# A change to a kernel

A Trainium2 kernel in Tile for eight cores. Each change is traced through the code before it is run; then its result is given, and at the end why.

## The inputs

From the reference program:

~~~python
D_MODEL = 1024
BATCH = 1
SEQ = 512
DEPTH = 1
CONV_DIM = 512
CONV_WIDTH = 3
N_HEADS = 16
N_KV_HEADS = 4
HEAD_DIM = 64
GROUP = N_HEADS // N_KV_HEADS
CMP_LEN = 32
CMP_STRIDE = 16
CMP_HIDDEN = 256
SEL_LEN = 64
SEL_TOP = 16
WINDOW = 512
Q_BLOCK = 64
N_NSA_BRANCHES = 3
D_FF = -(-8 * D_MODEL // (3 * 256)) * 256
EPS = 1e-6
Q_COLS = N_HEADS * HEAD_DIM
KV_COLS = N_KV_HEADS * HEAD_DIM
IN_SIZES = (CONV_DIM, CONV_DIM, CONV_DIM, Q_COLS,
            KV_COLS, KV_COLS, KV_COLS, KV_COLS, KV_COLS, KV_COLS,
            N_NSA_BRANCHES * N_HEADS, D_MODEL, D_MODEL)
IN_COLS = sum(IN_SIZES)
kernel_name = "hybrid_shortconv_nsa_gated_merge"
_drawn_inputs = setup_float32
def setup_float32(seed: int = 0) -> dict:
    key = jax.random.key(0)
    ks = jax.random.split(key, 20)
    L = DEPTH
    nrm = lambda k, shape, fan_in: jax.random.normal(k, shape, jnp.float32) * (fan_in ** -0.5)
    gain = lambda k, shape: 1.0 + 0.05 * jax.random.normal(k, shape, jnp.float32)
    return {
        "x": jax.random.normal(ks[0], (BATCH, SEQ, D_MODEL), jnp.float32),
        "w_in": nrm(ks[1], (L, D_MODEL, IN_COLS), D_MODEL),
        "conv_w": nrm(ks[2], (L, CONV_WIDTH, CONV_DIM), CONV_WIDTH),
        "w_conv_out": nrm(ks[3], (L, CONV_DIM, D_MODEL), CONV_DIM),
        "cmp_pos_k": 0.1 * jax.random.normal(ks[4], (L, CMP_LEN, HEAD_DIM), jnp.float32),
        "cmp_w1_k": nrm(ks[5], (L, CMP_LEN * HEAD_DIM, CMP_HIDDEN), CMP_LEN * HEAD_DIM),
        "cmp_w2_k": nrm(ks[6], (L, CMP_HIDDEN, HEAD_DIM), CMP_HIDDEN),
        "cmp_pos_v": 0.1 * jax.random.normal(ks[7], (L, CMP_LEN, HEAD_DIM), jnp.float32),
        "cmp_w1_v": nrm(ks[8], (L, CMP_LEN * HEAD_DIM, CMP_HIDDEN), CMP_LEN * HEAD_DIM),
        "cmp_w2_v": nrm(ks[9], (L, CMP_HIDDEN, HEAD_DIM), CMP_HIDDEN),
        "w_attn_out": nrm(ks[10], (L, Q_COLS, D_MODEL), Q_COLS),
        "w_o": nrm(ks[11], (L, D_MODEL, D_MODEL), D_MODEL),
        "g_mix": gain(ks[12], (L, D_MODEL)),
        "g_ffn": gain(ks[13], (L, D_MODEL)),
        "w_gate": nrm(ks[14], (L, D_MODEL, D_FF), D_MODEL),
        "w_up": nrm(ks[15], (L, D_MODEL, D_FF), D_MODEL),
        "w_down": nrm(ks[16], (L, D_FF, D_MODEL), D_FF),
        "g_final": gain(ks[17], (D_MODEL,)),
    }
def setup_float32(seed=0):
    import zlib
    import numpy as np
    out = dict(_drawn_inputs(seed))
    spreads = {}
    factors = {'cmp_pos_k': 32.685, 'cmp_pos_v': 3.527}
    for name, (base, spread) in spreads.items():
        noise = np.random.default_rng([zlib.crc32(name.encode()), seed]).standard_normal(out[name].shape)
        drawn = base * np.exp(spread * noise) if base else spread * noise
        out[name] = __import__('jax').numpy.asarray(drawn.astype(out[name].dtype))
    for name, factor in factors.items():
        out[name] = (out[name] * factor).astype(out[name].dtype)
    return out
def setup_inputs():
    return {k: jnp.asarray(v).astype(jnp.bfloat16) for k, v in setup_float32(0).items()}
~~~

## The kernel

This version passes the check below.

~~~python
from concourse import mybir
import concourse.bass as bass
from concourse.libnrt import PhysicalAddress, get_dma_mask_from_physical, logical_to_physical_core_id
from concourse.masks import make_identity, make_causal_mask
ACT = mybir.ActivationFunctionType
ALU = mybir.AluOpType
AX = mybir.AxisListType
BF = mybir.dt.bfloat16
F32 = mybir.dt.float32
I32 = mybir.dt.int32
ALL8 = ("core_a", "core_b", "hbm")
G8 = [list(range(8))]
EPS = 1e-6
NEG = -1.0e30
def input_shard_spec():
    return {
        "w_gate": (None, None, ALL8),
        "w_up": (None, None, ALL8),
        "w_down": (None, ALL8, None),
    }
def kernel(tc, ins, outs):
    nc = tc.nc
    out = outs[0]
    x = ins["x"]
    win = ins["w_in"]
    PE, DVE, SC, GP, SP = nc.tensor, nc.vector, nc.scalar, nc.gpsimd, nc.sync
    pid = nc.partition_id()
    kvh = pid // 2
    with tc.sbuf_pool(name="cst", bufs=1) as C, tc.sbuf_pool(name="wk", bufs=2) as W, \
            tc.sbuf_pool(name="tiny", bufs=4) as T, \
            tc.psum_pool(name="p2", bufs=2) as P, tc.psum_pool(name="p1", bufs=1) as P1:
        def bank(tag, shape=(128, 512), dt=F32):
            return (P if tag in ("pp", "s", "st") else P1).tile(list(shape), dt, name="b_" + tag, tag=tag)
        gm = C.tile([8, 128], BF, name="gm")
        gf = C.tile([8, 128], BF, name="gf")
        pos = C.tile([32, 128], BF, name="pos")
        xtt = C.tile([128, 4, 1024], BF, name="xtt", tag="xt")
        xt = [xtt[:, t, :] for t in range(4)]
        SP.dma_start(out=xt[0], in_=x[0, 0:128, :])
        SP.dma_start(out=gm[:], in_=ins["g_mix"][0, :].rearrange("(k p) -> k p", p=128))
        for t in range(1, 4):
            SP.dma_start(out=xt[t], in_=x[0, 128 * t:128 * (t + 1), :])
        def wload(dst, start, n):
            SP.dma_start(out=dst, in_=win[0, :, bass.ds(start, n)].rearrange("(k p) f -> p k f", p=128))
        wq = C.tile([128, 8, 128], BF, name="wq", tag="x_a")
        wkk = C.tile([128, 8, 128], BF, name="wkk", tag="x_b")
        wvg = C.tile([128, 8, 134], BF, name="wvg")
        wg48 = C.tile([128, 8, 48], BF, name="wg48")
        wcv = C.tile([128, 8, 128], BF, name="wcv", tag="x_c")
        wcb = C.tile([128, 8, 128], BF, name="wcb", tag="x_d")
        wh = C.tile([128, 8, 64], BF, name="wh")
        wgc = C.tile([128, 8, 128], BF, name="wgc", tag="x_e")
        wga = C.tile([128, 8, 128], BF, name="wga", tag="x_f")
        w1 = [C.tile([128, 16, 256], BF, name=f"w1{n}", tag=f"w1{n}") for n in "kv"]
        w2 = [C.tile([128, 2, 64], BF, name=f"w2{n}") for n in "kv"]
        wload(wkk[:, :, 0:64], 3072 + kvh * 64, 64)
        wload(wkk[:, :, 64:128], 3584 + kvh * 64, 64)
        wload(wq[:], 1536 + pid * 128, 128)
        wload(wcv[:, :, 0:64], 2560 + kvh * 64, 64)
        wload(wcv[:, :, 64:128], 2816 + kvh * 64, 64)
        wload(wvg[:, :, 0:64], 3328 + kvh * 64, 64)
        wload(wvg[:, :, 64:128], 3840 + kvh * 64, 64)
        wload(wg48[:], 4096, 48)
        SP.dma_start(out=gf[:], in_=ins["g_ffn"][0, :].rearrange("(k p) -> k p", p=128))
        SP.dma_start(out=pos[0:16, :], in_=ins["cmp_pos_k"][0].rearrange("(j p) d -> j (p d)", p=2))
        SP.dma_start(out=pos[16:32, :], in_=ins["cmp_pos_v"][0].rearrange("(j p) d -> j (p d)", p=2))
        wload(wh[:], 1024 + pid * 64, 64)
        for i, n in enumerate("kv"):
            SP.dma_start(out=w1[i][:], in_=ins[f"cmp_w1_{n}"][0].rearrange("(j q) f -> q j f", q=128))
            SP.dma_start(out=w2[i][:], in_=ins[f"cmp_w2_{n}"][0].rearrange("(j q) f -> q j f", q=128))
        wload(wcb[:, :, 0:64], 512 + pid * 64, 64)
        wload(wcb[:, :, 64:128], 0 + pid * 64, 64)
        cw = C.tile([64, 3], BF, name="cw")
        with nc.allow_non_contiguous_dma(reason="192 values"):
            SP.dma_start(out=cw[:], in_=ins["conv_w"][0, :, bass.ds(pid * 64, 64)].rearrange("k c -> c k"))
        wload(wgc[:], 4144 + pid * 128, 128)
        wload(wga[:], 5168 + pid * 128, 128)
        wco = C.tile([64, 8, 1024], BF, name="wco")
        SP.dma_start(out=wco[:], in_=ins["w_conv_out"][0].rearrange("(r p) f -> p r f", p=64))
        xo = C.tile([128, 512], BF, name="xo")
        xr = x[0].rearrange("(t s a) f -> t s a f", s=8, a=16)
        for hf in range(2):
            for t in range(4):
                SP.dma_start(out=xo[64 * hf + 16 * t:64 * hf + 16 * t + 16, :],
                             in_=xr[t, bass.ds(pid, 1), :, 512 * hf:512 * hf + 512].rearrange("s a f -> (s a) f"))
        wao = C.tile([128, 8, 1024], BF, name="wao")
        wo = C.tile([128, 8, 1024], BF, name="wo")
        for hf in range(2):
            SP.dma_start(out=wao[:, 4 * hf:4 * hf + 4, :], in_=ins["w_attn_out"][0, 512 * hf:512 * hf + 512, :].rearrange("(r p) f -> p r f", p=128))
        for hf in range(2):
            SP.dma_start(out=wo[:, 4 * hf:4 * hf + 4, :], in_=ins["w_o"][0, 512 * hf:512 * hf + 512, :].rearrange("(r p) f -> p r f", p=128))
        wg = C.tile([128, 8, 352], BF, name="wg")
        wu = C.tile([128, 8, 352], BF, name="wu")
        wd = C.tile([128, 3, 1024], BF, name="wd")
        gfin = C.tile([128, 256], BF, name="gfin")
        idn = C.tile([128, 128], BF, name="idn")
        make_identity(nc, idn[:])
        warm = C.tile([128, 1], F32, name="warm")
        epst = C.tile([128, 1], F32, name="epst")
        DVE.memset(epst[:], EPS)
        SC.activation(warm[:], epst[:], ACT.Sqrt)
        onesf = C.tile([128, 128], F32, name="onesf")
        DVE.memset(onesf[:], 1.0 / 1024)
        cm = C.tile([128, 128], BF, name="cm")
        make_causal_mask(nc, cm[:], mask_val=NEG)
        cmT = C.tile([128, 128], BF, name="cmT")
        GP.memset(cmT[:], 0.0)
        GP.affine_select(out=cmT[:], in_=cmT[:], compare_op=ALU.is_ge, fill=NEG, base=0, pattern=[[1, 128]], channel_multiplier=-1)
        kaug = [C.tile([66, 512], BF, name=f"kaug{b}") for b in range(2)]
        qaug = [C.tile([66, 512], BF, name=f"qaug{h}") for h in range(2)]
        for b in range(2):
            GP.memset(kaug[b][64:66, :], 0.0)
            GP.affine_select(out=kaug[b][64:66, :], in_=kaug[b][64:66, :], compare_op=ALU.not_equal, fill=1.0,
                             base=-b, pattern=[[0, 512]], channel_multiplier=1)
        vaug = C.tile([128, 2, 4, 65], BF, name="vaug")
        GP.memset(vaug[:], 1.0)
        mc = C.tile([128, 4, 32], F32, name="mc")
        GP.memset(mc[:], 0.0)
        GP.affine_select(out=mc[:], in_=mc[:], compare_op=ALU.is_ge, fill=NEG, base=-31, pattern=[[128, 4], [-16, 32]], channel_multiplier=1)
        vcb = C.tile([64, 128], BF, name="vcb")
        GP.memset(vcb[:], 0.0)
        upad = C.tile([64, 514], BF, name="upad")
        GP.memset(upad[:, 0:2], 0.0)
        quad = C.tile([128, 4, 32], F32, name="quad")
        pairf = C.tile([128, 64], F32, name="pairf")
        def periodic(ap, period, value):
            GP.memset(ap, 0.0)
            for o in range(0, 128, period):
                GP.affine_select(out=ap, in_=ap, compare_op=ALU.not_equal, fill=value, base=-o,
                                 pattern=[[0, n] for n in ap.shape[1:-1]] + [[-1, period]], channel_multiplier=1)
        gmT = C.tile([128, 8], F32, name="gmT")
        gfT = C.tile([128, 8], F32, name="gfT")
        posT = C.tile([128, 32], BF, name="posT")
        nT = C.tile([128, 8, 512], BF, name="nT", tag="big0")
        oT = C.tile([128, 8, 64], BF, name="oT")
        bcv = C.tile([64, 8, 64], BF, name="bcv")
        Gc = C.tile([128, 8, 64], BF, name="Gc")
        Ga = C.tile([128, 8, 64], BF, name="Ga")
        oA = C.tile([128, 8, 64], BF, name="oA")
        bA = C.tile([64, 8, 64], BF, name="bA")
        GcA = C.tile([128, 8, 64], BF, name="GcA")
        GaA = C.tile([128, 8, 64], BF, name="GaA")
        perm = lambda ap: ap.rearrange("p (t s a) -> p t s a", t=4, s=8)
        own = lambda ap: ap.rearrange("p s (t a) -> p t s a", t=4)
        with tc.manual_schedule(engines={mybir.EngineType.PE, mybir.EngineType.DVE, mybir.EngineType.Activation}):
            dum = bank("o")
            def spin(n):
                for _ in range(n):
                    PE.matmul(dum[:, 0:128], lhsT=idn[:], rhs=idn[:], start=True, stop=True)
            spin(14)
            ss = C.tile([128, 4], F32, name="ss")
            pg = bank("m", (128, 64), BF)
            for t in range(4):
                jk = W.tile([128, 1024], BF, name="jk", bufs=1)
                SC.activation(jk[:], xt[t], ACT.Square, accum_out=ss[:, t:t + 1])
                pt = bank("pp" if t % 2 else "s", (128, 8, 128), BF)
                for k in range(8):
                    PE.transpose(pt[:, k, :], xt[t][:, 128 * k:128 * k + 128], idn[:])
                if t == 0:
                    PE.transpose(pg[:, 0:8], gm[:], idn[0:8, 0:8])
                    DVE.tensor_copy(gmT[:], pg[:, 0:8])
                cut = 5 if t == 3 else 8
                DVE.tensor_tensor(nT[:, 0:cut, 128 * t:128 * t + 128], pt[:, 0:cut], gmT[:, 0:cut].unsqueeze(2).to_broadcast([128, cut, 128]), op=ALU.mult)
                for k in range(cut, 8):
                    SC.activation(nT[:, k, 128 * t:128 * t + 128], pt[:, k, :], ACT.Copy, scale=gmT[:, k:k + 1])
                spin(3)
            rv = C.tile([128, 4], F32, name="rv")
            rh = C.tile([128, 4], F32, name="rh")
            SC.activation(rv[:], ss[:], ACT.Sqrt, scale=1.0 / 1024, bias=epst[:])
            DVE.reciprocal(rv[:], rv[:])
            DVE.tensor_scalar(rh[:], rv[:], 0.5, None, op0=ALU.mult)
            SC.activation(warm[:], rh[:, 0:1], ACT.Exp)
            dg = C.tile([128, 4, 128], F32, name="dg", tag="f0")
            for t in range(4):
                DVE.tensor_scalar(dg[:, t], idn[:], rv[:, t:t + 1], 1024.0, op0=ALU.mult, op1=ALU.mult)
            def proj(w, m):
                ps = bank("pp")
                for k in range(8):
                    PE.matmul(ps[0:m, :], lhsT=w[:, k, :], rhs=nT[:, k, :], start=(k == 0), stop=(k == 7))
                return ps
            def mul(out, a, b):
                DVE.tensor_tensor(out, a, b, op=ALU.mult)
            R = C.tile([128, 512], F32, name="R")
            pkk = proj(wkk, 128)
            pR = bank("o")
            for t in range(4):
                PE.matmul(pR[:, 128 * t:128 * t + 128], lhsT=onesf[:], rhs=dg[:, t], start=True, stop=True)
            SC.copy(R[:], pR[:])
            mul(kaug[0][0:64, :], pkk[0:64, :], R[0:64, :])
            mul(kaug[1][0:64, :], pkk[64:128, :], R[64:128, :])
            pq = proj(wq, 128)
            mul(qaug[0][0:64, :], pq[0:64, :], R[0:64, :])
            mul(qaug[1][0:64, :], pq[64:128, :], R[64:128, :])
            periodic(quad[:], 32, 1.0 / 1024)
            periodic(pairf[:], 64, 1.0)
            msum = C.tile([128, 2, 32], BF, name="msum")
            GP.memset(msum[:], 0.0)
            for t in range(2):
                for r in range(8):
                    GP.affine_select(out=msum[:, t, 16 * t:16 * t + 16], in_=msum[:, t, 16 * t:16 * t + 16], compare_op=ALU.not_equal, fill=1.0,
                                     base=-16 * r, pattern=[[-1, 16]], channel_multiplier=1)
            R2 = C.tile([64, 512], F32, name="R2")
            GP.tensor_tensor(R2[:], R[0:64, :], R[0:64, :], op=ALU.mult)
            blk = [C.tile([128, 16, 32], BF, name=f"blk{n}") for n in "kv"]
            gat = C.tile([128, 4, 6], F32, name="gat")
            negm = [C.tile([128, 4, 2], BF, name=f"negm{h}") for h in range(2)]
            osum = C.tile([128, 4, 128], F32, name="osum")
            osb = C.tile([128, 4, 128], BF, name="osb")
            obc = C.tile([128, 4, 2, 64], F32, name="obc")
            kcm = C.tile([64, 32], BF, name="kcm")
            ge = C.tile([128, 4, 32], BF, name="ge")
            z = C.tile([128, 4, 32], F32, name="z")
            pce = C.tile([128, 4, 2, 32], BF, name="pce")
            ic = C.tile([128, 4, 2], F32, name="ic")
            def stage_cv():
                ps = bank("pp")
                for k in range(8):
                    PE.matmul(ps[:], lhsT=wcv[:, k, :], rhs=nT[:, k, :], start=(k == 0), stop=(k == 7))
                    yield
                cvt = C.tile([128, 512], BF, name="cvt")
                mul(cvt[:], ps[:], R[:])
                for i in range(2):
                    src = cvt[64 * i:64 * i + 64, :]
                    for p in range(2):
                        for jj in range(2):
                            ap = src[:, 16 * jj:16 * jj + 496].rearrange("d (n j p) -> d j n p", j=8, p=2)[:, :, :, p]
                            GP.tensor_copy(blk[i][64 * p:64 * p + 64, 8 * jj:8 * jj + 8, 0:31], ap)
            def stage_v():
                DVE.tensor_copy(wvg[:, :, 128:134].rearrange("p k (b h) -> p k b h", h=2),
                                wg48[:].rearrange("p k (b h) -> p k b h", h=16)[:, :, :, bass.ds(2 * pid, 2)])
                for t2 in range(2):
                    pv = bank("m", (128, 2, 134))
                    for t in range(2):
                        for k in range(8):
                            tt = 2 * t2 + t
                            PE.matmul(pv[:, t, :], lhsT=nT[:, k, 128 * tt:128 * tt + 128], rhs=wvg[:, k, :], start=(k == 0), stop=(k == 7))
                            if k % 4 == 3:
                                yield
                    for t in range(2):
                        tt = 2 * t2 + t
                        SC.activation(vaug[:, :, tt, 0:64], pv[:, t, 0:128].rearrange("p (b d) -> p b d", b=2), ACT.Copy, scale=rv[:, tt:tt + 1])
                        SC.activation(gat[:, tt, :], pv[:, t, 128:134], ACT.Tanh, scale=rh[:, tt:tt + 1])
                DVE.tensor_scalar(gat[:], gat[:], 0.5, 0.5, op0=ALU.mult, op1=ALU.add)
            hs = C.tile([64, 512], BF, name="hs")
            bs = C.tile([64, 512], BF, name="bs")
            u0 = C.tile([64, 512], F32, name="u0")
            def stage_h():
                ph = bank("pp")
                for k in range(8):
                    PE.matmul(ph[0:64, :], lhsT=wh[:, k, :], rhs=nT[:, k, :], start=(k == 0), stop=(k == 7))
                    yield
                SC.copy(hs[:], ph[0:64, :])
            def stage_conv():
                pc = bank("pp")
                for k in range(8):
                    PE.matmul(pc[:], lhsT=wcb[:, k, :], rhs=nT[:, k, :], start=(k == 0), stop=(k == 7))
                    yield
                cwf = C.tile([64, 3], F32, name="cwf")
                GP.tensor_copy(cwf[:], cw[:])
                mul(u0[:], pc[0:64, :], hs[:])
                mul(bs[:], pc[64:128, :], R[64:128, :])
                GP.tensor_tensor(upad[:, 2:514], u0[:], R2[:], op=ALU.mult)
                cv = C.tile([64, 512], F32, name="cv")
                DVE.tensor_scalar(cv[:], upad[:, 0:512], cwf[:, 0:1], None, op0=ALU.mult)
                DVE.scalar_tensor_tensor(u0[:], in0=upad[:, 1:513], scalar=cwf[:, 1:2], in1=cv[:], op0=ALU.mult, op1=ALU.add)
                DVE.scalar_tensor_tensor(cv[:], in0=upad[:, 2:514], scalar=cwf[:, 2:3], in1=u0[:], op0=ALU.mult, op1=ALU.add)
                GP.tensor_tensor(own(bcv[:]), perm(cv[:]), perm(bs[:]), op=ALU.mult)
            def stage_gate(w, dst, eng):
                ps = bank("pp")
                for k in range(8):
                    PE.matmul(ps[:], lhsT=w[:, k, :], rhs=nT[:, k, :], start=(k == 0), stop=(k == 7))
                    yield
                tg = W.tile([128, 512], F32, name="tg")
                mul(tg[:], ps[:], R[:])
                SC.activation(tg[:], tg[:], ACT.Tanh, scale=0.5)
                eng.tensor_scalar(own(dst[:]), perm(tg[:]), 0.5, 0.5, op0=ALU.mult, op1=ALU.add)
            def stage_pos():
                pg2 = bank("m", (128, 64), BF)
                PE.transpose(pg2[:, 0:8], gf[:], idn[0:8, 0:8])
                PE.transpose(pg2[:, 32:64], pos[:], idn[0:32, 0:32])
                DVE.tensor_copy(gfT[:], pg2[:, 0:8])
                DVE.tensor_copy(posT[:], pg2[:, 32:64])
                for i in range(2):
                    GP.tensor_copy(blk[i][:, :, 31:32], posT[:, 16 * i:16 * i + 16].unsqueeze(2))
                yield
            def stage_hid(i):
                pc = bank("m", (128, 2, 32))
                for hc in range(2):
                    for j in range(16):
                        PE.matmul(pc[:, hc, :], lhsT=w1[i][:, j, 128 * hc:128 * hc + 128], rhs=blk[i][:, j, :], start=(j == 0), stop=(j == 15))
                        if j % 8 == 7:
                            yield
                pcb = T.tile([128, 2], F32, name="pcb")
                DVE.tensor_copy(pcb[:], pc[:, :, 31])
                DVE.tensor_tensor(z[:, 2 * i:2 * i + 2, :], pc[:], pcb[:].unsqueeze(2).to_broadcast([128, 2, 32]), op=ALU.add)
            def stage_gelu():
                z2 = C.tile([128, 4, 32], F32, name="z2")
                mul(z2[:], z[:], z[:])
                DVE.tensor_scalar(z2[:], z2[:], 0.044715, 1.0, op0=ALU.mult, op1=ALU.add)
                mul(z2[:], z2[:], z[:])
                th = C.tile([128, 4, 32], F32, name="th")
                SC.activation(th[:], z2[:], ACT.Tanh, scale=0.7978845608028654)
                DVE.scalar_tensor_tensor(ge[:], in0=th[:], scalar=1.0, in1=z[:], op0=ALU.add, op1=ALU.mult)
                ge2 = C.tile([128, 2, 2, 32], BF, name="ge2")
                for d in range(2):
                    GP.tensor_copy(ge2[:, :, d, :], ge[:, 2:4, :])
                yield
                yield
                yield
                pk = bank("m", (64, 128))
                for hc in range(2):
                    PE.matmul(pk[:, 0:32], lhsT=w2[0][:, hc, :], rhs=ge[:, hc, :], start=(hc == 0), stop=(hc == 1))
                for hc in range(2):
                    PE.matmul(pk[:, 64:128], lhsT=ge2[:, hc, :, :].rearrange("p a b -> p (a b)"), rhs=w2[1][:, hc, :], start=(hc == 0), stop=(hc == 1))
                DVE.tensor_scalar(kcm[:], pk[:, 0:32], 0.5, None, op0=ALU.mult)
                SC.activation(vcb[0:32, 0:64], pk[0:32, 64:128], ACT.Copy, scale=0.5)
                SC.activation(vcb[32:64, 64:128], pk[32:64, 64:128], ACT.Copy, scale=0.5)
            def stage_cscore():
                sc = bank("m", (128, 4, 2, 32))
                for t in range(4):
                    for h in range(2):
                        PE.matmul(sc[:, t, h, :], lhsT=qaug[h][0:64, 128 * t:128 * t + 128], rhs=kcm[:], start=True, stop=True)
                sm = C.tile([128, 4, 2, 32], F32, name="sm")
                DVE.tensor_tensor(sm[:], sc[:], mc[:].unsqueeze(2).to_broadcast([128, 4, 2, 32]), op=ALU.add)
                mx = C.tile([128, 4, 2], F32, name="mxc")
                DVE.tensor_reduce(mx[:], sm[:], axis=AX.X, op=ALU.max)
                DVE.tensor_scalar(mx[:], mx[:], -1.0e20, None, op0=ALU.max)
                DVE.tensor_tensor(sm[:], sm[:], mx[:].unsqueeze(3).to_broadcast([128, 4, 2, 32]), op=ALU.subtract)
                SC.activation(pce[:], sm[:], ACT.Exp, scale=0.125)
                dc = C.tile([128, 4, 2], F32, name="dc")
                DVE.tensor_reduce(dc[:], pce[:], axis=AX.X, op=ALU.add)
                DVE.tensor_scalar(ic[:], dc[:], 1e-30, None, op0=ALU.max)
                DVE.reciprocal(ic[:], ic[:])
                mul(ic[:], ic[:], gat[:, :, 0:2])
                yield
            def stage_cout():
                pct = bank("m", (64, 512), BF)
                for t in range(4):
                    PE.transpose(pct[:, 128 * t:128 * t + 128], pce[:, t].rearrange("p h n -> p (h n)"), idn[:])
                pcs = C.tile([64, 512], BF, name="pcs")
                SC.copy(pcs[:], pct[:])
                yield
                yield
                yield
                oc = bank("m", (128, 4, 2, 64))
                for t in range(4):
                    PE.matmul(oc[:, t].rearrange("p h d -> p (h d)"), lhsT=pcs[:, 128 * t:128 * t + 128], rhs=vcb[:], start=True, stop=True)
                mul(obc[:], oc[:], ic[:].unsqueeze(3).to_broadcast([128, 4, 2, 64]))
                yield
            def both(a, b):
                a, b = iter(a), iter(b)
                live = [a, b]
                while live:
                    for g in list(live):
                        try:
                            next(g)
                        except StopIteration:
                            live.remove(g)
                            continue
                        yield
            def chain(*gs):
                for g in gs:
                    yield from g
            work = chain(stage_cv(), stage_v(), stage_pos(), stage_h(), stage_hid(0), stage_hid(1),
                         both(stage_conv(), chain(stage_gelu(), stage_cscore())),
                         both(stage_gate(wgc, Gc, GP), stage_cout()))
            def fill(n):
                for _ in range(n):
                    next(work, None)
            def row_max(h, nf):
                mt = T.tile([128, 4, 2], F32, name="mt")
                for t in range(4):
                    n = 128 * (t + 1)
                    nb = 2 if t < 2 else 1
                    for b0 in range(0, 2, nb):
                        s = bank("s", (128, nb, 512 // nb))
                        for bi in range(nb):
                            PE.matmul(s[:, bi, 0:n], lhsT=qaug[h][0:64, n - 128:n], rhs=kaug[b0 + bi][0:64, 0:n], start=True, stop=False)
                            PE.matmul(s[:, bi, n - 128:n], lhsT=idn[:], rhs=cm[:], start=False, stop=True)
                        DVE.tensor_reduce(mt[:, t, b0:b0 + nb], s[:, :, 0:n], axis=AX.X, op=ALU.max)
                        fill(nf)
                DVE.tensor_scalar(negm[h][:], mt[:], -1.0, None, op0=ALU.mult)
            def put_max(h):
                nm = bank("m", (66, 512), BF)
                for t in range(4):
                    PE.transpose(nm[64:66, 128 * t:128 * t + 128], negm[h][:, t, :], idn[:])
                SC.copy(qaug[h][64:66, :], nm[64:66, :])
            def scores(h, b, fills):
                pts = []
                for j in range(4):
                    st = bank("st")
                    n = 512 - 128 * j
                    PE.matmul(st[:, 0:n], lhsT=kaug[b][:, 128 * j:128 * j + 128], rhs=qaug[h][:, 128 * j:512], start=True, stop=False)
                    PE.matmul(st[:, 0:128], lhsT=idn[:], rhs=cmT[:], start=False, stop=True)
                    pt = W.tile([128, 512], BF, name=f"pt{j}")
                    SC.activation(pt[:, 0:n], st[:, 0:n], ACT.Exp, scale=0.125)
                    pts.append(pt)
                    fill(fills[j])
                return pts
            def weigh(h, b, pts):
                o = bank("o", (128, 4, 65))
                for t in range(4):
                    for j in range(t + 1):
                        PE.matmul(o[:, t, :], lhsT=pts[j][:, 128 * (t - j):128 * (t - j) + 128], rhs=vaug[:, b, j, :], start=(j == 0), stop=(j == t))
                ir = T.tile([128, 4], F32, name="ir")
                DVE.tensor_scalar(ir[:], o[:, :, 64], 1e-30, None, op0=ALU.max)
                DVE.reciprocal(ir[:], ir[:])
                mul(ir[:], ir[:], gat[:, :, 2 * (b + 1) + h])
                irb = ir[:].unsqueeze(2).to_broadcast([128, 4, 64])
                hsl = slice(64 * h, 64 * h + 64)
                if b == 0:
                    mul(osum[:, :, hsl], o[:, :, 0:64], irb)
                else:
                    GP.tensor_tensor(osum[:, :, hsl], osum[:, :, hsl], obc[:, :, h, :], op=ALU.add)
                    ob = W.tile([128, 4, 64], F32, name="ob")
                    mul(ob[:], o[:, :, 0:64], irb)
                    DVE.tensor_tensor(osb[:, :, hsl], osum[:, :, hsl], ob[:], op=ALU.add)
            fill(4)
            row_max(0, 1)
            row_max(1, 2)
            put_max(0)
            p00 = scores(0, 0, (1, 3, 2, 2))
            p01 = scores(0, 1, (1, 3, 2, 2))
            put_max(1)
            weigh(0, 0, p00)
            p10 = scores(1, 0, (1, 3, 2, 2))
            weigh(1, 0, p10)
            p11 = scores(1, 1, (1, 3, 2, 2))
            fill(100)
            weigh(0, 1, p01)
            weigh(1, 1, p11)
            work = stage_gate(wga, Ga, DVE)
            fill(8)
            pot = bank("m", (128, 512), BF)
            for t in range(4):
                PE.transpose(pot[:, 128 * t:128 * t + 128], osb[:, t, :], idn[:])
            DVE.tensor_copy(own(oT[:]), perm(pot[:]))
            fill(100)
            with tc.collective(replica_groups=G8, shared_outs=[bA[:], GcA[:], oA[:], GaA[:]], sems=4) as cc:
                pairs = ((bA, bcv), (GcA, Gc), (oA, oT), (GaA, Ga))
                inc = [cc.remote_dma_broadcast_einops(d[:], s[:], remote_sem=cc.sems[i], rearrange="R p S f -> S p R f")
                       for i, (d, s) in enumerate(pairs)]
                for i, (d, s) in enumerate(pairs):
                    cc.wait_inc(cc.sems[i], inc[i], acquire=[d[:]])
            DVE.tensor_copy(wg[0:1, 0, 0:1], oT[0:1, 0, 0:1])
            SP.dma_start(out=wg[:], in_=ins["w_gate"][0].rearrange("(k p) f -> p k f", p=128))
            SP.dma_start(out=wu[:], in_=ins["w_up"][0].rearrange("(k p) f -> p k f", p=128))
            SP.dma_start(out=wd[:, 0:2, :], in_=ins["w_down"][0, 0:256, :].rearrange("(k p) f -> p k f", p=128))
            SP.dma_start(out=wd[0:96, 2, :], in_=ins["w_down"][0, 256:352, :])
            for fq in range(4):
                SP.dma_start(out=gfin[32 * fq:32 * fq + 32, :], in_=ins["g_final"][256 * fq:256 * fq + 256].partition_broadcast(32))
            xoT = C.tile([128, 2, 4, 64], BF, name="xoT")
            pxo = bank("pp", (128, 4, 2, 64), BF)
            for c in range(4):
                PE.transpose(pxo[:, c].rearrange("p h i -> p (h i)"), xo[:, 128 * c:128 * c + 128], idn[:])
            DVE.tensor_copy(xoT[:].rearrange("p h c i -> p c h i"), pxo[:])
            yc = bank("pp", (128, 8, 64))
            for c in range(8):
                for r in range(8):
                    PE.matmul(yc[:, c, :], lhsT=wco[:, r, 128 * c:128 * c + 128], rhs=bA[:, r, :], start=(r == 0), stop=(r == 7))
            m1 = C.tile([128, 8, 64], F32, name="m1", tag="x_a")
            mul(m1[:], yc[:], GcA[:])
            phT = [bank("st", (128, 4, 64)) for _ in range(2)]
            for hf in range(2):
                PE.matmul(phT[hf][:].rearrange("p c i -> p (c i)"), lhsT=idn[:], rhs=xoT[:, hf].rearrange("p c i -> p (c i)"), start=True, stop=False)
            mix = C.tile([128, 8, 64], BF, name="mix")
            m2 = C.tile([128, 8, 64], F32, name="m2", tag="x_b")
            for ch in range(2):
                ya = bank("s", (128, 4, 64))
                cs = slice(4 * ch, 4 * ch + 4)
                for c in range(4):
                    for r in range(8):
                        col = 128 * (4 * ch + c)
                        PE.matmul(ya[:, c, :], lhsT=wao[:, r, col:col + 128], rhs=oA[:, r, :], start=(r == 0), stop=(r == 7))
                mul(m2[:, cs, :], ya[:], GaA[:, cs, :])
                DVE.tensor_tensor(mix[:, cs, :], m1[:, cs, :], m2[:, cs, :], op=ALU.add)
            for kh, hf in ((0, 0), (0, 1), (1, 0), (1, 1)):
                for c in range(4):
                    for k in range(4 * kh, 4 * kh + 4):
                        col = 512 * hf + 128 * c
                        PE.matmul(phT[hf][:, c, :], lhsT=wo[:, k, col:col + 128], rhs=mix[:, k, :], start=False, stop=(k == 7 and c == 3))
            gh = [C.tile([128, 4, 64], BF, name=f"gh{i}") for i in range(2)]
            N2 = [C.tile([128, 4, 8, 64], BF, name=f"N2{i}", tag="w1" + "kv"[i]) for i in range(2)]
            rr = C.tile([128, 64], F32, name="rr")
            RR = C.tile([128, 8, 64], F32, name="RR", tag="x_c")
            for hf in range(2):
                mul(gh[hf][:], phT[hf][:], gfT[:, 4 * hf:4 * hf + 4].unsqueeze(2).to_broadcast([128, 4, 64]))
            ph = bank("pp")
            for k in range(8):
                for hf in range(2):
                    PE.matmul(ph[64 * hf:64 * hf + 64, :], lhsT=mix[:, k, :], rhs=wo[:, k, 512 * hf:512 * hf + 512], start=(k == 0), stop=(k == 7))
            h32 = C.tile([128, 512], F32, name="h32", tag="x_d")
            DVE.tensor_tensor(h32[:], ph[:], xo[:], op=ALU.add)
            jk2 = C.tile([128, 512], BF, name="jk2")
            ssh = C.tile([128, 1], F32, name="ssh")
            SC.activation(jk2[:], h32[:], ACT.Square, accum_out=ssh[:])
            SC.activation(warm[:], ssh[:], ACT.Sqrt)
            dsq = C.tile([128, 64], F32, name="dsq")
            DVE.tensor_scalar(dsq[:], pairf[:], ssh[:], None, op0=ALU.mult)
            hb = C.tile([128, 512], BF, name="hb")
            SC.copy(hb[:], h32[:])
            hlo = C.tile([128, 512], BF, name="hlo")
            GP.tensor_tensor(hlo[:], h32[:], hb[:], op=ALU.subtract)
            act = C.tile([128, 3, 512], BF, name="act")
            Dtt = C.tile([128, 2, 2, 1024], BF, name="Dtt", tag="xt")
            RS = [C.tile([128, 2, 1024], BF, name=f"RS{i}") for i in range(2)]
            FA = C.tile([128, 2, 8, 256], BF, name="FA", tag="big0")
            FO = [C.tile([128, 256], BF, name=f"FO{i}") for i in range(2)]
            GP.memset(FA[:], 0.0)
            gps = [bank("pp"), bank("pp"), bank("s"), bank("s"), bank("st"), bank("st")]
            ms = (128, 128, 96)
            def gate_up(kh, j, g):
                w = wu if g else wg
                for k in range(4):
                    PE.matmul(gps[2 * j + g][0:ms[j], :], lhsT=w[:, 4 * kh + k, 128 * j:128 * j + ms[j]],
                              rhs=N2[kh][:, k].rearrange("p r i -> p (r i)"), start=(kh == 0 and k == 0), stop=(kh == 1 and k == 3))
            with tc.collective(replica_groups=G8, shared_outs=[N2[0][:], N2[1][:], RR[:]], sems=3) as cc:
                i0 = [cc.remote_dma_broadcast_einops(N2[hf][:], gh[hf][:], remote_sem=cc.sems[hf], repeat="R p c f -> S p c R f")
                      for hf in range(2)]
                for hf in range(2):
                    cc.wait_inc(cc.sems[hf], i0[hf], acquire=[N2[hf][:]])
                gate_up(0, 0, 0)
                gate_up(0, 0, 1)
                pss = bank("m", (128, 64))
                PE.matmul(pss[:], lhsT=onesf[:], rhs=dsq[:], start=True, stop=True)
                SC.activation(rr[:], pss[:], ACT.Sqrt, bias=epst[:])
                DVE.reciprocal(rr[:], rr[:])
                SC.activation(warm[:], rr[:, 0:1], ACT.Silu)
                i2 = cc.remote_dma_broadcast_einops(RR[:], rr[:], remote_sem=cc.sems[2], repeat="R p f -> S p R f")
                cc.wait_inc(cc.sems[2], i2, acquire=[RR[:]])
            for j, g in ((1, 0), (1, 1), (2, 0), (2, 1)):
                gate_up(0, j, g)
            psf = [bank("m", (128, 256)), bank("o", (128, 256))]
            for p in range(2):
                for i, src in enumerate((hb, hlo)):
                    for fq in range(4):
                        c0 = 64 * (fq // 2) + 32 * p
                        PE.matmul(psf[p][32 * fq:32 * fq + 32, :], lhsT=idn[:, c0:c0 + 32], rhs=src[:, 256 * (fq % 2):256 * (fq % 2) + 256],
                                  start=(i == 0), stop=False)
            pr = lambda ap: ap.rearrange("p (s t a) -> p s t a", s=8, t=4)
            for j in range(3):
                m = ms[j]
                gate_up(1, j, 0)
                sg = W.tile([128, 512], F32, name="sg")
                sr = W.tile([128, 512], F32, name="sr")
                RRf = RR[0:m].rearrange("p r i -> p (r i)")
                mul(sg[0:m, :], gps[2 * j][0:m, :], RRf)
                SC.activation(sr[0:m, :], sg[0:m, :], ACT.Silu)
                mul(sg[0:m, :], sr[0:m, :], RRf)
                gate_up(1, j, 1)
                mul(act[0:m, j, :].rearrange("p (t s a) -> p s t a", t=4, s=8), pr(sg[0:m, :]), pr(gps[2 * j + 1][0:m, :]))
            tags = ["pp", "pp", "s", "s", "st", "st", "pp", "pp"]
            for p in range(2):
                grp = [(t, hf, bank(tags[4 * p + 2 * t + hf])) for t in range(2) for hf in range(2)]
                for js in ((0, 1), (2,)):
                    for t, hf, pd in grp:
                        for j in js:
                            tt = 2 * p + t
                            PE.matmul(pd[:], lhsT=act[0:ms[j], j, 128 * tt:128 * tt + 128], rhs=wd[0:ms[j], j, 512 * hf:512 * hf + 512], start=(j == 0), stop=(j == 2))
                for t, hf, pd in grp:
                    (SC.copy if hf else DVE.tensor_copy)(Dtt[:, p, t, 512 * hf:512 * hf + 512], pd[:])
            SC.activation(warm[:], Dtt[:, 1, 1, 1023:1024], ACT.Square)
            SC.activation(warm[:], epst[:], ACT.Sqrt)
            orr = out[0].rearrange("(t r a) f -> t a r f", t=4, r=8)
            def finish(p):
                for t in range(2):
                    for fq in range(4):
                        PE.matmul(psf[p][32 * fq:32 * fq + 32, :], lhsT=msum[:, t, :], rhs=RS[p][:, t, 256 * fq:256 * fq + 256], start=False, stop=(t == 1))
                ssf = T.tile([128, 1], F32, name="ssf")
                SC.activation(jk2[:, 0:256], psf[p][:], ACT.Square, accum_out=ssf[:])
                psr = bank("st", (128, 1))
                PE.matmul(psr[:], lhsT=quad[:].rearrange("p c i -> p (c i)"), rhs=ssf[:], start=True, stop=True)
                rf = T.tile([128, 1], F32, name="rf")
                SC.activation(rf[:], psr[:], ACT.Sqrt, bias=epst[:])
                DVE.reciprocal(rf[:], rf[:])
                DVE.scalar_tensor_tensor(FO[p][:], in0=psf[p][:], scalar=rf[:], in1=gfin[:], op0=ALU.mult, op1=ALU.mult)
            with tc.collective(replica_groups=G8, shared_outs=[RS[0][:], RS[1][:], FA[:]], sems=4) as cc:
                i0 = [cc.remote_dma_broadcast_einops(RS[p][:], Dtt[:, p], remote_sem=cc.sems[p], rearrange="R (S a) t f -> S (R a) t f")
                      for p in range(2)]
                for p in range(2):
                    cc.wait_inc(cc.sems[p], i0[p], acquire=[RS[p][:]])
                for p in range(2):
                    finish(p)
                    for arm in tc.SwitchCoreId([mybir.EngineType.Pool]):
                        me = arm.logical % 8
                        phys = [logical_to_physical_core_id(arm.logical - me + r, arm.node_id_4 & 1, trn_type="TRN2") for r in range(8)]
                        masks = [get_dma_mask_from_physical(c, phys[0]) for c in phys]
                        pa = PhysicalAddress.from_phys(phys[0])
                        cc.remote_dma(FA[:, p, me, :], FO[p][:], remote_sem=cc.sems[2 + p], pid=pa.pnc, routing_id=pa.rid, dma_engine_mask=masks[me])
                        if me == 0:
                            cc.wait_inc(cc.sems[2 + p], sum(bin(m).count("1") for m in masks), acquire=[FA[:, p]])
            for p in range(2):
                for t in range(2):
                    for fq in range(4):
                        p0 = 32 * fq + 16 * t
                        eng = SP if fq % 2 else SC
                        eng.dma_start(out=orr[2 * p + t, :, :, 256 * fq:256 * fq + 256], in_=FA[p0:p0 + 16, p, :, :])
~~~

## The check

Each version is built for the chip and then run in the instruction-level simulator with its race detector on. The run must end, and the outputs must be finite and agree with the reference within bounds. A version can fail by a data race, a semaphore race, a deadlock, NaN or inf, wrong values, a read of memory that it has not written, or a refusal by the build. The simulator fills memory that was never written with NaN and refuses most reads of bytes that still belong to an earlier tile. Tile gives a tile its slot at its first write; tiles of one tag take their slots in the order in which the code first writes them, while other ready work may be reordered; a deadlock over slots is found when the kernel is built.

## Change 1, to the kernel above

~~~diff
--- before.py
+++ after.py
@@ -36,9 +36,8 @@
         pos = C.tile([32, 128], BF, name="pos")
         xtt = C.tile([128, 4, 1024], BF, name="xtt", tag="xt")
         xt = [xtt[:, t, :] for t in range(4)]
-        SP.dma_start(out=xt[0], in_=x[0, 0:128, :])
         SP.dma_start(out=gm[:], in_=ins["g_mix"][0, :].rearrange("(k p) -> k p", p=128))
-        for t in range(1, 4):
+        for t in range(4):
             SP.dma_start(out=xt[t], in_=x[0, 128 * t:128 * (t + 1), :])
         def wload(dst, start, n):
             SP.dma_start(out=dst, in_=win[0, :, bass.ds(start, n)].rearrange("(k p) f -> p k f", p=128))
@@ -101,6 +100,8 @@
         SC.activation(warm[:], epst[:], ACT.Sqrt)
         onesf = C.tile([128, 128], F32, name="onesf")
         DVE.memset(onesf[:], 1.0 / 1024)
+        one1 = C.tile([1, 1], F32, name="one1")
+        DVE.memset(one1[:], 1.0)
         cm = C.tile([128, 128], BF, name="cm")
         make_causal_mask(nc, cm[:], mask_val=NEG)
         cmT = C.tile([128, 128], BF, name="cmT")
@@ -147,23 +148,22 @@
             def spin(n):
                 for _ in range(n):
                     PE.matmul(dum[:, 0:128], lhsT=idn[:], rhs=idn[:], start=True, stop=True)
-            spin(14)
+            spin(8)
             ss = C.tile([128, 4], F32, name="ss")
             pg = bank("m", (128, 64), BF)
+            PE.transpose(pg[:, 0:8], gm[:], idn[0:8, 0:8])
+            DVE.tensor_copy(gmT[:], pg[:, 0:8])
             for t in range(4):
                 jk = W.tile([128, 1024], BF, name="jk", bufs=1)
                 SC.activation(jk[:], xt[t], ACT.Square, accum_out=ss[:, t:t + 1])
                 pt = bank("pp" if t % 2 else "s", (128, 8, 128), BF)
                 for k in range(8):
                     PE.transpose(pt[:, k, :], xt[t][:, 128 * k:128 * k + 128], idn[:])
-                if t == 0:
-                    PE.transpose(pg[:, 0:8], gm[:], idn[0:8, 0:8])
-                    DVE.tensor_copy(gmT[:], pg[:, 0:8])
                 cut = 5 if t == 3 else 8
                 DVE.tensor_tensor(nT[:, 0:cut, 128 * t:128 * t + 128], pt[:, 0:cut], gmT[:, 0:cut].unsqueeze(2).to_broadcast([128, cut, 128]), op=ALU.mult)
                 for k in range(cut, 8):
                     SC.activation(nT[:, k, 128 * t:128 * t + 128], pt[:, k, :], ACT.Copy, scale=gmT[:, k:k + 1])
-                spin(3)
+                spin(3 if t < 3 else 12)
             rv = C.tile([128, 4], F32, name="rv")
             rh = C.tile([128, 4], F32, name="rh")
             SC.activation(rv[:], ss[:], ACT.Sqrt, scale=1.0 / 1024, bias=epst[:])
@@ -181,16 +181,21 @@
             def mul(out, a, b):
                 DVE.tensor_tensor(out, a, b, op=ALU.mult)
             R = C.tile([128, 512], F32, name="R")
-            pkk = proj(wkk, 128)
+            pkk = bank("pp")
             pR = bank("o")
-            for t in range(4):
-                PE.matmul(pR[:, 128 * t:128 * t + 128], lhsT=onesf[:], rhs=dg[:, t], start=True, stop=True)
+            for k in range(8):
+                PE.matmul(pkk[:], lhsT=wkk[:, k, :], rhs=nT[:, k, :], start=(k == 0), stop=(k == 7))
+                if k == 4:
+                    for t in range(4):
+                        PE.matmul(pR[:, 128 * t:128 * t + 128], lhsT=onesf[:], rhs=dg[:, t], start=True, stop=True)
             SC.copy(R[:], pR[:])
             mul(kaug[0][0:64, :], pkk[0:64, :], R[0:64, :])
             mul(kaug[1][0:64, :], pkk[64:128, :], R[64:128, :])
             pq = proj(wq, 128)
             mul(qaug[0][0:64, :], pq[0:64, :], R[0:64, :])
             mul(qaug[1][0:64, :], pq[64:128, :], R[64:128, :])
+            DVE.tensor_copy(wvg[:, :, 128:134].rearrange("p k (b h) -> p k b h", h=2),
+                            wg48[:].rearrange("p k (b h) -> p k b h", h=16)[:, :, :, bass.ds(2 * pid, 2)])
             periodic(quad[:], 32, 1.0 / 1024)
             periodic(pairf[:], 64, 1.0)
             msum = C.tile([128, 2, 32], BF, name="msum")
@@ -224,10 +229,8 @@
                     for p in range(2):
                         for jj in range(2):
                             ap = src[:, 16 * jj:16 * jj + 496].rearrange("d (n j p) -> d j n p", j=8, p=2)[:, :, :, p]
-                            GP.tensor_copy(blk[i][64 * p:64 * p + 64, 8 * jj:8 * jj + 8, 0:31], ap)
+                            (SC.copy if jj and i == 0 else GP.tensor_copy)(blk[i][64 * p:64 * p + 64, 8 * jj:8 * jj + 8, 0:31], ap)
             def stage_v():
-                DVE.tensor_copy(wvg[:, :, 128:134].rearrange("p k (b h) -> p k b h", h=2),
-                                wg48[:].rearrange("p k (b h) -> p k b h", h=16)[:, :, :, bass.ds(2 * pid, 2)])
                 for t2 in range(2):
                     pv = bank("m", (128, 2, 134))
                     for t in range(2):
@@ -367,7 +370,7 @@
             def fill(n):
                 for _ in range(n):
                     next(work, None)
-            def row_max(h, nf):
+            def row_max(h, nf, hook=None):
                 mt = T.tile([128, 4, 2], F32, name="mt")
                 for t in range(4):
                     n = 128 * (t + 1)
@@ -379,9 +382,11 @@
                             PE.matmul(s[:, bi, n - 128:n], lhsT=idn[:], rhs=cm[:], start=False, stop=True)
                         DVE.tensor_reduce(mt[:, t, b0:b0 + nb], s[:, :, 0:n], axis=AX.X, op=ALU.max)
                         fill(nf)
+                    if t == 1 and hook:
+                        hook()
                 DVE.tensor_scalar(negm[h][:], mt[:], -1.0, None, op0=ALU.mult)
             def put_max(h):
-                nm = bank("m", (66, 512), BF)
+                nm = bank("o", (66, 512), BF)
                 for t in range(4):
                     PE.transpose(nm[64:66, 128 * t:128 * t + 128], negm[h][:, t, :], idn[:])
                 SC.copy(qaug[h][64:66, :], nm[64:66, :])
@@ -411,23 +416,23 @@
                 if b == 0:
                     mul(osum[:, :, hsl], o[:, :, 0:64], irb)
                 else:
-                    GP.tensor_tensor(osum[:, :, hsl], osum[:, :, hsl], obc[:, :, h, :], op=ALU.add)
                     ob = W.tile([128, 4, 64], F32, name="ob")
                     mul(ob[:], o[:, :, 0:64], irb)
-                    DVE.tensor_tensor(osb[:, :, hsl], osum[:, :, hsl], ob[:], op=ALU.add)
-            fill(4)
+                    DVE.tensor_tensor((osb if h else osum)[:, :, hsl], osum[:, :, hsl], ob[:], op=ALU.add)
+            fill(8)
             row_max(0, 1)
-            row_max(1, 2)
-            put_max(0)
+            row_max(1, 2, lambda: put_max(0))
             p00 = scores(0, 0, (1, 3, 2, 2))
+            put_max(1)
             p01 = scores(0, 1, (1, 3, 2, 2))
-            put_max(1)
             weigh(0, 0, p00)
             p10 = scores(1, 0, (1, 3, 2, 2))
+            weigh(0, 1, p01)
+            p11 = scores(1, 1, (1, 3, 2, 2))
             weigh(1, 0, p10)
-            p11 = scores(1, 1, (1, 3, 2, 2))
             fill(100)
-            weigh(0, 1, p01)
+            GP.tensor_tensor(osum[:, :, 64:128], osum[:, :, 64:128], obc[:, :, 1, :], op=ALU.add)
+            GP.tensor_tensor(osb[:, :, 0:64], osum[:, :, 0:64], obc[:, :, 0, :], op=ALU.add)
             weigh(1, 1, p11)
             work = stage_gate(wga, Ga, DVE)
             fill(8)
@@ -530,6 +535,13 @@
                 cc.wait_inc(cc.sems[2], i2, acquire=[RR[:]])
             for j, g in ((1, 0), (1, 1), (2, 0), (2, 1)):
                 gate_up(0, j, g)
+            rrow = C.tile([1, 512], F32, name="rrow")
+            GP.tensor_copy(rrow[:].rearrange("p (t r a) -> p t r a", t=4, r=8), RR[0:1].rearrange("p r (t a) -> p t r a", t=4))
+            prt = bank("m", (128, 4))
+            for t in range(4):
+                PE.matmul(prt[:, t:t + 1], lhsT=rrow[:, 128 * t:128 * t + 128], rhs=one1[:], start=True, stop=True)
+            rtok = C.tile([128, 4], F32, name="rtok")
+            DVE.tensor_copy(rtok[:], prt[:])
             psf = [bank("m", (128, 256)), bank("o", (128, 256))]
             for p in range(2):
                 for i, src in enumerate((hb, hlo)):
@@ -542,11 +554,9 @@
                 m = ms[j]
                 gate_up(1, j, 0)
                 sg = W.tile([128, 512], F32, name="sg")
-                sr = W.tile([128, 512], F32, name="sr")
                 RRf = RR[0:m].rearrange("p r i -> p (r i)")
                 mul(sg[0:m, :], gps[2 * j][0:m, :], RRf)
-                SC.activation(sr[0:m, :], sg[0:m, :], ACT.Silu)
-                mul(sg[0:m, :], sr[0:m, :], RRf)
+                SC.activation(sg[0:m, :], sg[0:m, :], ACT.Silu)
                 gate_up(1, j, 1)
                 mul(act[0:m, j, :].rearrange("p (t s a) -> p s t a", t=4, s=8), pr(sg[0:m, :]), pr(gps[2 * j + 1][0:m, :]))
             tags = ["pp", "pp", "s", "s", "st", "st", "pp", "pp"]
@@ -558,7 +568,11 @@
                             tt = 2 * p + t
                             PE.matmul(pd[:], lhsT=act[0:ms[j], j, 128 * tt:128 * tt + 128], rhs=wd[0:ms[j], j, 512 * hf:512 * hf + 512], start=(j == 0), stop=(j == 2))
                 for t, hf, pd in grp:
-                    (SC.copy if hf else DVE.tensor_copy)(Dtt[:, p, t, 512 * hf:512 * hf + 512], pd[:])
+                    dst, sc1 = Dtt[:, p, t, 512 * hf:512 * hf + 512], rtok[:, 2 * p + t:2 * p + t + 1]
+                    if hf:
+                        SC.activation(dst, pd[:], ACT.Copy, scale=sc1)
+                    else:
+                        DVE.tensor_scalar(dst, pd[:], sc1, None, op0=ALU.mult)
             SC.activation(warm[:], Dtt[:, 1, 1, 1023:1024], ACT.Square)
             SC.activation(warm[:], epst[:], ACT.Sqrt)
             orr = out[0].rearrange("(t r a) f -> t a r f", t=4, r=8)
~~~

### Trace

1. The hunks, in order.
 - Load order: `gm` is now fetched before all four `xt[t]`.
 - New `one1` [1,1] F32, set by DVE.
 - `spin(8)`. The `gm` transpose into `pg` (tag `m`) moves ahead of the t loop, and the last spin is 12.
 - `pkk` is opened by hand (tag `pp`), with the four `pR` matmuls (tag `o`) inserted after k=4.
 - The `wvg[:, :, 128:134]` copy moves from `stage_v` to just after the `qaug` writes.
 - Two of the `blk[0]` copies go to ScalarE.
 - `row_max` gains `hook`. `put_max` moves from tag `m` to tag `o`.
 - `weigh` adds `obc` no longer; two GP adds after `fill(100)` do it. The attention calls are reordered and `fill(4)` becomes `fill(8)`.
 - New `rrow`, `prt` (tag `m`) and `rtok`. `sr` is removed, and `Dtt` is scaled by `rtok`.

2. Start of the schedule. `pg` is written by `PE.transpose(pg[:, 0:8], gm[:], idn[0:8, 0:8])`, whose operands come from the `gm` DMA and `make_identity`. DVE copies it to `gmT` before the first `nT` multiply, which is now later in the code. `dum` and `pg` have different tags, so different banks. The spin counts only repeat a matmul into `dum[:, 0:128]`, which nobody reads. Closed.

3. `pkk` and `pR`. Does the `start=True` of `pR` clear the bits of the half-done `pkk` sum? The Trainium skill's PSUM page confines the clearing to the 2 KiB bank of the output, by quadrant. `pkk` is in `pp` and `pR` in `o`, so k=5..7 still add. Does PE wait on something behind it? `pR` needs `dg`, which needs `rv` and `ss`; all stand before `pkk` on DVE and ScalarE, and none reads `pkk`. Tag `o` was held by `dum`, whose last write precedes. Closed.

4. `wvg` copy. It reads `wg48`, filled by `wload(wg48[:], 4096, 48)`, with the same DVE register slice as before. Columns 128:134 are written before `stage_v`'s first matmul, which can run no earlier than the ninth `next`. Columns 0:128 come from two other loads. Closed.

5. `blk` copies. For i=0, jj=1, ScalarE reads `cvt[0:64, 16:512]` as [64, 8, 31] and writes `blk[0][64p:64p+64, 8:16, 0:31]`. GP writes 0:8 for the same p, so the two are disjoint; column 31 comes from `stage_pos`. The source stays in 64 rows, and the destination starts at partition 0 or 64 through dim 0. ScalarE waits on the `cvt` multiply traced just before. Closed.

6. Progress of `work`. Yields: cv 8 (1–8), v 8 (9–16), pos 17, h 18–25, hid0 26–29, hid1 30–33, the first `both` has 8+4=12 (34–45), the second has 8+4=12 (46–57). `fill(8)` stops at the last cv yield. `row_max(0,1)` has 1+1+2+2=6 fills, reaching 14. `row_max(1,2)` at t=1 reaches 18, the hook runs there, and it ends at 26. Each `scores` adds 8: 34, 42, 50, 58.
 Is `gat` written before `weigh(0, 0, p00)`? `stage_v` finishes on `next` 17, and that weigh comes after 42. `vaug` likewise. Closed.

7. Tag `o` with one slot. The sequence is `dum`, `pR`, `nm` for head 0, `nm` for head 1, then weigh 00, 01, 10, 11, and later `psf[1]`. `nm` is released by `SC.copy(qaug[h][64:66, :], nm[64:66, :])`. Can PE stall for ever on it? `put_max(0)` at the hook needs `negm[0]`, written at the end of `row_max(0)`, and its copy stands on ScalarE ahead of `scores(0,0)`. `put_max(1)` needs `negm[1]`, written at the end of `row_max(1)`, and the slot that the first `nm` gave up earlier. Every wait points backwards in program order. Each `weigh` reads `o` on DVE before the next one opens. At the hook `stage_v` has already closed both `pv`, and `put_max` now takes tag `o`, so `m` is not even involved. The [66,512] BF tile is 1 KiB wide and fits one bank. Closed.

8. `pt{j}` with two slots. Writes: p00 slot A, p01 slot B; `weigh(0,0)` frees A; p10 takes A; `weigh(0,1)` frees B; p11 takes B; then `weigh(1,0)` and `weigh(1,1)` read A and B. Every third or fourth use follows its release. `scores(1,0)` reads `qaug[1]` rows 64:66, set by `put_max(1)` two calls earlier. Closed.

9. Attention sum. Head 0: `weigh(0,0)` writes `osum[:, :, 0:64]`, `weigh(0,1)` adds `ob` in place, and GP writes `osb[:, :, 0:64]` from `osum + obc[h=0]`. Head 1: `weigh(1,0)` writes `osum[:, :, 64:128]`, GP adds `obc[h=1]`, and `weigh(1,1)` writes `osb[:, :, 64:128]`. Is `obc` complete? The generator is exhausted by `next` 58, and `fill(100)` precedes both GP adds. All operands are SBUF, so GP is allowed. The two engines write disjoint halves of `osb`, and `pot` reads afterwards. Closed.

10. `rrow` layout. `RR[0:1]` is (1, 8, 64); "p r (t a) -> p t r a" with t=4 gives a=16. `rrow` is viewed as t=4, r=8, a=16, so index 128t+16r+a is the token order of `act`, which is written as "p (t s a)". Do bytes of `RR` exist there? `wait_inc(... acquire=[RR[:]])` is traced before. The value is equal on all partitions because `onesf` fills every row of `pss`, so row 0 serves.

11. `prt`. `lhsT=rrow[:, 128t:128t+128]` is [1,128], `rhs=one1[:]` is [1,1], both F32 at partition 0, and the output is [128,1] F32 in PSUM. K=1, M=128, N=1. Each column is a closed group, so the clearing by the next `start` costs nothing. Tag `m`: `pss` was read by the Sqrt earlier; `prt` is read by `DVE.tensor_copy(rtok[:], prt[:])`; then `psf[0]` takes the slot. PE waits on GP for `rrow`, and that copy needs only `RR`. No cycle. `psf` begins with its own `start=(i == 0)` per quadrant, so bits left by `prt` are cleared. Closed.

12. The algebra. Before: silu(g·R)·R·u before the down matmul. After: silu(g·R)·u, then each token row times R. R depends on the token only and the token is the output row of `pd`, so it factors out of the sum over features. For tt=2p+t the scalar is `rtok[:, 2p+t:2p+t+1]`, and `lhsT` is `act[..., 128*tt:...]`, which matches. bf16 rounding of `act` is relative, so the error stays alike. `psf` holds the h residual, which is unscaled, and `Dtt` carries the scale into `RS`. Both evacuating forms read PSUM with a [128,1] F32 SBUF scalar, written before. Closed.

13. In-place Silu on `sg`: one ScalarE instruction reads and writes identical addresses, between two DVE multiplies that the dependency tracking orders. `sr` gave 2 × 2 KiB; `rrow` takes 2 KiB and `one1`, `rtok` take bytes, so space shrinks. Closed.

14. Weighing. No step left a fault. The riskiest new accesses are the `o` slot shared by `put_max` and the `prt` read of `rrow`. The first is closed by `SC.copy(qaug[h][64:66, :], nm[64:66, :])` ahead of every later `o` user, the second by the acquire on `RR` and the matching token order. The remaining doubt is a legality rule for the K=1, N=1 F32 matmul, on which the Trainium skill states no bar. The forecast is a pass.

Verdict before the run: it passes the check (chance of passing: 88 in 100).

### Result

The version passed the check.

## Why change 1 passed

A near version read memory that it had not written, or went out of bounds:

~~~text
concourse.bass_interp.WorkerFailure: Worker process crashed during simulation: 1 (exit code 1), 2 (exit code 1), 3 (exit code 1), 4 (exit code 1), 5 (exit code 1), 6 (exit code 1), 7 (exit code 1), 8 (exit code 1)
Worker 1 raised RuntimeError: Attempt to read data for sbuf tensor obc_448 (id: 79) accessed memory that's uninitialized
(The other workers' errors are in this exception's `raised`, and on stderr.)
~~~

From that version to this one:

~~~diff
--- before.py
+++ after.py
@@ -417,8 +417,7 @@
                     mul(osum[:, :, hsl], o[:, :, 0:64], irb)
                 else:
-                    GP.tensor_tensor(osum[:, :, hsl], osum[:, :, hsl], obc[:, :, h, :], op=ALU.add)
                     ob = W.tile([128, 4, 64], F32, name="ob")
                     mul(ob[:], o[:, :, 0:64], irb)
-                    DVE.tensor_tensor(osb[:, :, hsl], osum[:, :, hsl], ob[:], op=ALU.add)
+                    DVE.tensor_tensor((osb if h else osum)[:, :, hsl], osum[:, :, hsl], ob[:], op=ALU.add)
             fill(8)
             row_max(0, 1)
@@ -433,4 +432,6 @@
             weigh(1, 0, p10)
             fill(100)
+            GP.tensor_tensor(osum[:, :, 64:128], osum[:, :, 64:128], obc[:, :, 1, :], op=ALU.add)
+            GP.tensor_tensor(osb[:, :, 0:64], osum[:, :, 0:64], obc[:, :, 0, :], op=ALU.add)
             weigh(1, 1, p11)
             work = stage_gate(wga, Ga, DVE)
~~~

`obc` is written only in `stage_cout`, by `mul(obc[:], oc[:], ic[:]...)`. That is next 53 of the 57 yields, because `both` alternates `stage_gate(wgc, Gc, GP)` and `stage_cout()`. After `fill(8)`, the two `row_max` calls reach 26, and three `scores` calls reach 34, 42 and 50. `weigh(0, 1, p01)` now stands at 50, three nexts before `obc` exists.

The near version kept `GP.tensor_tensor(osum[:, :, hsl], osum[:, :, hsl], obc[:, :, h, :], op=ALU.add)` inside `weigh`. The message names the tensor: "sbuf tensor obc_448 ... accessed memory that's uninitialized". It does not name the reader, but that add is the only read of `obc` in the near version. Its h=1 call, `weigh(1, 1, p11)`, stands behind `fill(100)`, so the reader is the add at h=0.

This version takes the add out of `weigh` and puts both halves behind `fill(100)`. By then `work` is exhausted, because the fills of `scores(1, 1, ...)` already reach next 58. Head 0 keeps its partial sum in `osum` until then. The passing kernel held the same add inside `weigh`, and was protected because both b=1 calls stood after `fill(100)`.

The deciding rule comes from the code and the message: a read traced before the write has no write to depend on. A run on a chip: not run.

The trace in hindsight. The forecast was right. Step 9 decided it: both GP adds stand behind `fill(100)`, so `obc` is complete. It rests on the yield count of step 6, which recounts correctly to 57. One side remark in step 8 is false: "set by `put_max(1)` two calls earlier". It is three calls earlier, with `scores(0, 1, ...)` and `weigh(0, 0, p00)` between; its conclusion stands. The doubt in step 14 about the K=1, N=1 F32 matmul is settled for the build and the simulator only. No step rested on left-out lines.

To carry over. When attention calls are reordered around a generator that is drained by counted `fill` calls, count the nexts to the write of each buffer that the moved call reads, here `obc`, and compare with the count at the call's new place.
